# A change to a kernel

A Trainium2 kernel in raw Bass. Each change is traced through the code before it is run; then its result is given, and at the end why.

## The inputs

From the reference program:

~~~python
D_MODEL = 1024
BATCH = 1
SEQ = 512
DEPTH = 2
HEAD_DIM = 64
ROPE_THETA = 10000.0
NORM_EPS = 1e-6
BLOCK = 128
A_HEADS = 6
IDX_HEADS = 8
IDX_DIM = 64
TOPK_MAX = 256
B_GROUPS = ((128, 1), (512, 4), (2048, 16))
B_HEADS_PER_GROUP = 4
B_HEADS = B_HEADS_PER_GROUP * len(B_GROUPS)
C_HEADS = 8
C_KV_HEADS = 2
C_WINDOW = 128
N_BRANCHES = 3
D_FF = 4 * D_MODEL
IN_WIDTHS = (A_HEADS * HEAD_DIM, HEAD_DIM, HEAD_DIM,
             IDX_HEADS * IDX_DIM, IDX_DIM, IDX_HEADS,
             B_HEADS * HEAD_DIM, B_HEADS * HEAD_DIM, B_HEADS * HEAD_DIM,
             C_HEADS * HEAD_DIM, C_KV_HEADS * HEAD_DIM, C_KV_HEADS * HEAD_DIM,
             N_BRANCHES * D_MODEL)
IN_WIDTH = sum(IN_WIDTHS)
SB_HEADS = 4
MLA_HEADS = 4
RWKV_HEADS = 8
SB_WIDTH = SB_HEADS * HEAD_DIM
MLA_WIDTH = MLA_HEADS * HEAD_DIM
RWKV_WIDTH = RWKV_HEADS * HEAD_DIM
MIX_WIDTH = SB_WIDTH + MLA_WIDTH + RWKV_WIDTH
MLA_Q_LORA = 192
MLA_KV_LORA = 128
MLA_NOPE_DIM = 64
MLA_ROPE_DIM = 32
def setup_inputs(seed=0):
    out = dict(first_inputs(seed))
    for name, value in second_inputs(seed + 1).items():
        if name != "x":
            out[name + "_2"] = value
    return out
def setup_inputs(seed=0):
    import zlib
    import numpy as np
    out = dict(_drawn_inputs(seed))
    spreads = {}
    factors = {'idx_k_norm': 3.262,
     'sinks': 8.0,
     'mla_q_norm_2': 8.0,
     'mla_kv_norm_2': 8.0,
     'rwkv_w2_2': 3.809,
     'rwkv_a0_2': 6.695,
     'rwkv_gn_g_2': 8.0,
     'rwkv_gn_b_2': 8.0,
     'ffn_conv_b_2': 8.0}
    for name, (base, spread) in spreads.items():
        noise = np.random.default_rng([zlib.crc32(name.encode()), seed]).standard_normal(out[name].shape)
        drawn = base * np.exp(spread * noise) if base else spread * noise
        out[name] = __import__('jax').numpy.asarray(drawn.astype(out[name].dtype))
    for name, factor in factors.items():
        out[name] = (out[name] * factor).astype(out[name].dtype)
    return out
~~~

## The kernel

This version passes the check below. Parts that the changes do not touch are left out, as marked.

~~~python
from contextlib import ExitStack
import numpy as np
import concourse.bass as bass
from concourse import mybir
F32 = mybir.dt.float32
F32R = mybir.dt.float32r
I32 = mybir.dt.int32
ALU = mybir.AluOpType
ACT = mybir.ActivationFunctionType
AX_X = mybir.AxisListType.X
P = 128
L = 512
D = 1024
DC = D // P
TB = L // P
DEPTH = 2
HD = 64
A_HEADS, IDX_HEADS, B_GROUP_HEADS, C_HEADS = 6, 8, 4, 8
# ... lines 19 to 21 left out
NEG = -1.0e30
# ... lines 23 to 40 left out
P1_ATTN, P1_MLP, P1_IK, P1_SINK, P1_FINAL, P1_NSINK = 0, 8, 16, 17, 25, 40
# ... lines 42 to 46 left out
Q_LORA, NOPE, RD = 192, 64, 32
QW = NOPE + RD
# ... lines 49 to 67 left out
class Signal:
    def __init__(self, sem, base=0):
        self.sem, self.n, self.base = sem, 0, base
    def up(self, instruction, by=1):
        instruction.then_inc(self.sem, by)
        self.n += by
        return self.sem, self.base + self.n
class Banks:
    def __init__(self, start=0, count=8):
        self.fills, self.at, self.next, self.count = [start] * 8, {}, 0, count
    def plan(self, name):
        b = self.next
        self.next = (b + 1) % self.count
        self.fills[b] += 1
        self.at[name] = (b, self.fills[b], 0)
    def plan_body(self, names, times):
        at = []
        before = list(self.fills)
# ... lines 86 to 94 left out
def build(nc, d, debug=False, stop=None):
    ctx = ExitStack()
    with ctx:
# ... lines 98 to 104 left out
        def place(name, at, *shape, dt=F32):
            n = int(np.prod(shape))
            assert at >= 0 and at + n <= ROOM
            return nc.alloc_sbuf_tensor_at(name, [P, *shape], dt, offset=BASE + 4 * at)
        h = place("h", 0, DC, L)
        cst = place("cst", 4096, 4800)
        prm = place("prm", 8896, 200)
        small = place("small", 9096, 64)
        ctx.enter_context(nc.sbuf_tensor("fence", [P, ROOM], F32))
        ps = ctx.enter_context(nc.psum_tensor("ps", [P, 8, L], F32))
# ... lines 115 to 124 left out
        for turn, names in enumerate((SHARED + EVEN, SHARED + ODD)):
            sems = []
            own = [sem(f"{n}_{turn}") for n in ("act_own", "dve_own", "loaded")]
# ... lines 128 to 131 left out
        sems, full, read, landed, S, act_own, dve_own, loaded = sets[0]
        def close_block():
            nonlocal sems, full, read, landed, S, act_own, dve_own, loaded
            nums = [x.num for x in sems]
            assert sorted(nums) == list(range(min(nums), max(nums) + 1))
            sems, full, read, landed, S, act_own, dve_own, loaded = sets[1 if sems is sets[0][0] else 0]
            nc.gpsimd.sem_clear(range(min(nums), max(nums) + 1))
        ident = cst[:, C1_ID:C1_ID + P]
# ... lines 140 to 142 left out
        u_hi, u_lo = place("u_hi", 9160, DC, L, dt=F32R), place("u_lo", 13256, DC, L, dt=F32R)
        qk = place("qk", 34488, N_QK, L)
        av, bv = place("av", 48312, TB, HD), place("bv", 48568, TB, 12 * HD)
        cv, iw = place("cv", 51640, TB, 2 * HD), place("iw", 52152, TB, IDX_HEADS)
        cos, sin = place("cos", 52184, L)[:, :], place("sin", 52696, L)[:, :]
        four = place("four", 17352, 4, L)
        swp, ikn, iksq = four[:, 0:2, :], four[:, 2, :], four[:, 3, :]
# ... lines 150 to 154 left out
        def weight_room(tag, at, raws, width=2048, split_at=None):
# ... lines 156 to 162 left out
        W2 = weight_room("d", 39880, 2)
        def fetch_ahead(sy, raw, w, k, width):
            for j in range(2):
# ... lines 166 to 174 stand in the diff
                sy.sem_inc(landed[j], 16)
        def bank_to_fill(pe, jobs, name, it=None):
            b, n, per = jobs.at[name]
            if per:
                pe.wait_ge(read[b], it * per + (n - 1))
            elif n > 1:
                pe.wait_ge(read[b], n - 1)
            return b
        def bank_filled(eng, jobs, name, it=None):
            b, n, per = jobs.at[name]
            eng.wait_ge(full[b], it * per + n if per else n)
            return b
        def read_of(jobs, name, it=None):
            b, n, per = jobs.at[name]
            return read[b], (it * per + n if per else n)
        def norm_squares(act, wait_h, sq):
            for c in range(DC):
                if wait_h:
                    act.wait_ge(S["h_ready"], c + 1)
                if c >= 4:
                    act.wait_ge(S["sq_used"], c - 3)
                nc.scalar.activation(sq[:, c % 4, :], h[:, c, :], ACT.Square).then_inc(S["squared"], 1)
        def norm_sum(pe, jobs, name, sq):
            b = bank_to_fill(pe, jobs, name)
            for c in range(DC):
                pe.wait_ge(S["squared"], c + 1)
                m = nc.tensor.matmul(ps[:, b, :], ones, sq[:, c % 4, :], start=(c == 0), stop=(c == DC - 1))
                m.then_inc(full[b] if c == DC - 1 else S["sq_used"], 1)
        RSTD = ps[:, 7, :]
        token_cols = small[:, 44:44 + TB]
        flat = place("flat", 10696, TB, P)
        def token_sum(pe, b, c, sq):
            for tb in range(TB):
                m = nc.tensor.matmul(ps[:, b, 2 * tb:2 * tb + 2], sq[:, tb * P:(tb + 1) * P], ones[:, 0:2],
                                     start=(c == 0 and tb == 0), stop=(c == DC - 1), skip_group_check=True)
            return m
        def square_adds(pool, total, sq, count=DC - 1):
            for c in range(1, count):
                pool.wait_ge(S["squared"], c + 1)
                if c > 1:
                    pool.wait_ge(S["sq_used"], c - 1)
                nc.gpsimd.tensor_tensor(total, sq[:, 0, :] if c == 1 else total, sq[:, c % sq.shape[1], :], ALU.add)\
                  .then_inc(S["sq_used"], 1)
# ... lines 218 to 231 stand in the diff
                m = nc.tensor.transpose(RSTD[:, tb * P:(tb + 1) * P], flat[:, tb, :], ident)
            m.then_inc(S["turned"], 1)
        normed = place("normed", 13256, DC, L)
        def apply_and_low(dve, gain):
            for c in range(DC):
                nc.vector.scalar_tensor_tensor(normed[:, c, :], h[:, c, :], prm[:, gain + c:gain + c + 1], RSTD, ALU.mult, ALU.mult)\
                  .then_inc(S["normed"], 1)
                if c % 2 == 0 and c > 0:
                    low_part(dve, nc.vector, c - 1, S["u_lo_dve"])
            low_part(dve, nc.vector, DC - 1, S["u_lo_dve"])
        def split_normed(act, behind={}):
            for c in range(DC):
                act.wait_ge(S["normed"], c + 1)
                nc.scalar.activation(u_hi[:, c, :], normed[:, c, :], ACT.Copy).then_inc(S["u_hi"], 1)
                if c in behind:
                    behind[c]()
        def low_part(eng, ops, c, done):
            eng.wait_ge(S["u_hi"], c + 1)
# ... lines 250 to 255 stand in the diff
        def norm_inverse(dve, jobs, name, own, roots, r):
            b = bank_filled(dve, jobs, name)
            nc.vector.tensor_scalar(r, ps[:, b, :], 1.0 / D, 1e-6, ALU.mult, ALU.add).then_inc(read[b], 1)
            dve.wait_ge(S["root"], roots)
            dve.wait_ge(*own.up(nc.vector.reciprocal(r, r)))
        def norm_apply(dve, gain, r, x, dst=None, lo=False):
            for c in range(DC):
                if c >= 4 and dst is None:
                    dve.wait_ge(S["u_lo"], c - 3)
                nc.vector.scalar_tensor_tensor(x[:, c % 4, :] if dst is None else dst[:, c, :], h[:, c, :],
                                               prm[:, gain + c:gain + c + 1], r, ALU.mult, ALU.mult)\
                  .then_inc(S["normed"], 1)
# ... lines 268 to 271 left out
        def split_u_hi(act, x):
            for c in range(DC):
                act.wait_ge(S["normed"], c + 1)
                nc.scalar.activation(u_hi[:, c, :], x[:, c % 4, :], ACT.Copy).then_inc(S["u_hi"], 1)
        def lo_chunk(eng, x, c):
            eng.wait_ge(S["u_hi"], c + 1)
            eng.tensor_tensor(u_lo[:, c, :], x[:, c % 4, :], u_hi[:, c, :].bitcast(F32), ALU.subtract).then_inc(S["u_lo"], 1)
# ... lines 279 to 281 left out
        def split_w_hi(act, W, k, count, width=2048):
            raw, hi, lo = W
            nc.scalar.activation(hi[:, k % 2, 0:width], raw[:, k % raw.shape[1], 0:width], ACT.Copy).then_inc(S["w_hi"], 1)
        def split_w_lo(dve, W, k, count, width=2048):
            raw, hi, lo = W
            dve.wait_ge(S["w_hi"], count)
            nc.vector.tensor_tensor(lo[:, k % 2, 0:width], raw[:, k % raw.shape[1], 0:width],
                                    hi[:, k % 2, 0:width].bitcast(F32), ALU.subtract).then_inc(S["w_lo"], 1)
# ... lines 290 to 293 left out
        def arriving(pe, tiles):
            for c in range(DC):
                pe.wait_ge(S["u_hi"], c + 1)
                for out, w_hi, w_lo in tiles:
                    nc.tensor.matmul(out, w_hi[:, c, :], u_hi[:, c, :], start=(c == 0), stop=False)
                    nc.tensor.matmul(out, w_lo[:, c, :], u_hi[:, c, :], start=False, stop=False)
                wait_low(pe, c)
                ms = [nc.tensor.matmul(out, w_hi[:, c, :], u_lo[:, c, :], start=False, stop=(c == DC - 1)) for out, w_hi, w_lo in tiles]
            return ms
        def dense_tile(pe, jobs, name, W, k, half, first_wait=None, it=None, x=None, first=0):
# ... lines 304 to 355 left out
        def fetch_next2(sy, layer, room):
# ... lines 357 to 359 left out
            for i in range(AHEAD):
                to = WP_raw[:, i, :].rearrange("p (k c) -> p k c", c=256)
                cols = lambda k, at, n: (d["w2"][layer:layer + 1, k, :, 0:2048]
# ... lines 363 to 377 left out
        jobs = Banks()
# ... lines 379 to 484 left out
        for layer in range(DEPTH):
            VPAIR = [i for i, k in enumerate(SLABS) if k >= S1_V][0::2]
            of_slab = lambda k: [t for t in (2 * k, 2 * k + 1) if k < S1_V and t < N_QK and t not in SHARED_TILE.values()]
            TILES = [t for k in SLABS for t in of_slab(k)]
# ... lines 489 to 541 left out
            with nc.Block() as block:
# ... lines 543 to 554 left out
                def _(pe, jobs=jobs):
                    def tile(i, *ts):
                        bs = [bank_to_fill(pe, jobs, ("t", t)) for t in ts]
                        tiles = [(ps[:, b, :], *(w.rearrange("p (k c) -> p k c", c=256)[:, :, t % 2 * P:(t % 2 + 1) * P]
                                                 for w in (WA_hi[:, i % 3, :], WA_lo[:, i % 4, :]))) for b, t in zip(bs, ts)]
                        if ts[0] == 0:
                            ms = arriving(pe, tiles)
                        else:
                            out, w_hi, w_lo = tiles[0]
                            ms = [product3(out, w_hi[:, c, :], w_lo[:, c, :], u_hi[:, c, :], u_lo[:, c, :], c == 0, c == DC - 1)
# ... lines 565 to 609 left out
                def _(act, jobs=jobs):
                    act.sem_inc(S["w_hi"], AHEAD)
# ... lines 612 to 621 left out
                    def index(b, hp):
                        for e in range(2):
# ... lines 624 to 627 left out
                            nc.scalar.activation(rel[:, e, 0:(b + 1) * P], ps[:, bank, 0:(b + 1) * P], ACT.Relu,
                                                 scale=HD ** -0.5).then_inc(read[bank], 1)
                    for i, k in enumerate(SLABS):
                        if i in VPAIR:
# ... lines 632 to 637 left out
                            for tb in range(TB):
# ... lines 639 to 641 left out
                                else:
# ... lines 643 to 646 left out
                                    nc.scalar.activation(iw[:, tb, :], ps[:, b, at + 3 * HD:at + 3 * HD + IDX_HEADS], ACT.Copy,
                                                         scale=IDX_HEADS ** -0.5).then_inc(read[b], 1)
# ... lines 649 to 766 left out
            FIRST = 1024
# ... lines 768 to 796 left out
            MIN_AT, DEN_AT, INV_AT, SINK_AT, PART_AT = 0, 8, 16, 24, 32
# ... lines 798 to 800 left out
            with nc.Block() as block:
# ... lines 802 to 809 left out
                def _(pe, jobs=jobs):
# ... lines 811 to 838 left out
                    def turn(k):
                        x, w = exps(k)
                        n = w // P
                        for part, cs in enumerate(turned(k)):
                            last, mine = cs[-1] // n, heads_of_dve(k)
# ... lines 844 to 889 left out
                def _(act, jobs=jobs):
                    for s0, s1, s2, s3, s4 in steps():
                        if s1 is not None:
# ... lines 893 to 897 left out
                            for e in range(2):
                                nc.scalar.activation(x[:, e, 0:w], x[:, e, 0:w], ACT.Exp, bias=per_unit(MIN_AT, k)[:, e:e + 1],
                                                     scale=-1.0, accum_out=per_unit(DEN_AT, k)[:, e:e + 1]).then_inc(S["exped"], 1)
                        if s4 is not None:
                            k = s4
                            bank = bank_filled(act, jobs, ("o", k))
                            tile, cols = o_place(units[k])
# ... lines 905 to 923 left out
                def _(dve, jobs=jobs):
# ... lines 925 to 927 left out
                    for s0, s1, s2, s3, s4 in steps():
                        if s0 is not None:
# ... lines 930 to 942 left out
                            for part, m in enumerate(mask):
                                n = m.shape[1]
                                for e in range(2):
                                    bank = bank_filled(dve, jobs, ("logits", k, part, e))
                                    out = (mn if br == "A" else part1 if part else part0)[:, e:e + 1]
                                    i = nc.vector.tensor_tensor_reduce(out=x[:, e, part * L:part * L + n], in0=ps[:, bank, 0:n], in1=m,
                                                                       scale=-(HD ** -0.5), scalar=-NEG, op0=ALU.add, op1=ALU.min,
# ... lines 950 to 956 left out
                            elif br == "C":
                                sink = slice(2 * j, 2 * j + 2)
                                dve.wait_ge(*own.up(nc.vector.tensor_tensor(mn, part0, prm[:, P1_NSINK:P1_NSINK + C_HEADS][:, sink],
                                                                            ALU.min)))
                                nc.vector.tensor_tensor(per_unit(SINK_AT, k), mn, prm[:, P1_SINK:P1_SINK + C_HEADS][:, sink],
                                                        ALU.add).then_inc(S["row_min"], 1)
                            else:
                                dve.sem_inc(S["row_min"], 1)
                        if s4 is not None:
                            k = s4
                            bank = bank_filled(dve, jobs, ("o", k))
                            tile, cols = o_place(units[k])
                            dve.wait_ge(S["o_kept"], k + 1)
                            nc.vector.tensor_tensor(o_lo[:, tile, cols], ps[:, bank, 0:P], o_hi[:, tile, cols].bitcast(F32),
                                                    ALU.subtract).then_inc(read[bank], 1)
# ... lines 972 to 975 left out
                        if s1 is not None:
# ... lines 977 to 988 left out
                            if k == len(units) - 1:
                                dve.wait_ge(S["first_hi"], 1)
                                nc.vector.tensor_tensor(WC[2][:, 0, 0:FIRST], WC[0][:, 0, 0:FIRST], WC[1][:, 0, 0:FIRST].bitcast(F32),
                                                        ALU.subtract)
# ... lines 993 to 995 left out
            BR = {0: (0, 3), 1: (3, 2), 2: (5, 4)}
            jobs = Banks(start=1)
# ... lines 998 to 1004 stand in the diff
                return ("gate", j // 2, 1) if j % 2 == 0 else ("branch", j // 2, 2)
            with nc.Block() as block:
                @block.sync
                def _(sy, jobs=jobs):
# ... lines 1009 to 1011 left out
                    banks_counted(sy)
# ... lines 1013 to 1020 left out
                def _(pe, jobs=jobs):
                    for it in range(DC // 2):
                        for q in range(2):
                            for j in range(3):
# ... lines 1025 to 1029 left out
                                for c in range(DC):
                                    m = product3(ps[:, b, :], w_hi[:, c, :], w_lo[:, c, :], u_hi[:, c, :], u_lo[:, c, :],
# ... lines 1032 to 1039 left out
                                                 o_lo[:, t0 + c, :], c == 0, c == n - 1)
                                m.then_inc(full[b], 1)
                    for n in range(DC):
# ... lines 1043 to 1055 stand in the diff
                    nc.scalar.activation(WC[1][:, 0, FIRST:SLOT], WC[0][:, 0, FIRST:SLOT], ACT.Copy).then_inc(S["w_hi"], 1)
                    act.wait_ge(landed[1], 16)
                    split_w_hi(act, WC, 1, 2, SLOT)
                    with act.Fori(0, DC // 2) as it:
                        for q in range(2):
# ... lines 1061 to 1068 left out
                            nc.scalar.activation(m_hi[:, bass.ds(it * 2 + q, 1), :].rearrange("p a c -> p (a c)"), gtmp[:, 0, :],
                                                 ACT.Copy).then_inc(S["m_hi"], 1)
                            act.wait_ge(landed[1], it * 32 + 16 * (q + 2))
                            split_w_hi(act, WC, 1, None, SLOT)
                    nc.scalar.activation(small[:, 40:41], ones[:, 0:1], ACT.Sqrt)
# ... lines 1074 to 1079 stand in the diff
                    for k in range(2, N_WO):
                        act.wait_ge(landed[k % 2], 16 * ((N_MERGE + k) // 2 + 1))
                        b, n, _ = jobs.at["wo", 2 * (k - 2) + 1]
                        act.wait_ge(full[b], n)
                        split_w_hi(act, WC, k, None, SLOT)
                        squares(2 * k - 4, 2 * k - 3)
                    squares(4)
# ... lines 1087 to 1094 stand in the diff
                @block.vector
                def _(dve, jobs=jobs):
                    dve.sem_inc(S["gated"], 1)
                    dve.sem_inc(S["m_lo"], 1)
                    dve.wait_ge(S["w_hi"], 1)
                    nc.vector.tensor_tensor(WC[2][:, 0, FIRST:SLOT], WC[0][:, 0, FIRST:SLOT], WC[1][:, 0, FIRST:SLOT].bitcast(F32),
                                            ALU.subtract).then_inc(S["w_lo"], 1)
                    split_w_lo(dve, WC, 1, 2, SLOT)
                    with dve.Fori(0, DC // 2) as it:
                        for q in range(2):
# ... lines 1105 to 1115 left out
                            nc.vector.tensor_tensor(gtmp[:, 0, :], gtmp[:, 0, :], gtmp[:, 1, :], ALU.add).then_inc(dve_own, 1)
                            dve.wait_ge(*read_of(jobs, ("branch", q, 2), it))
                            dve.wait_ge(dve_own, it * 2 + (q + 1))
                            nc.vector.tensor_tensor(gtmp[:, 0, :], gtmp[:, 0, :], gtmp[:, 2, :], ALU.add).then_inc(S["gated"], 1)
                            n = it * 2 + (q + 1)
                            dve.wait_ge(S["m_hi"], n)
                            t = bass.ds(it * 2 + q, 1)
                            nc.vector.tensor_tensor(m_lo[:, t, :].rearrange("p a c -> p (a c)"), gtmp[:, 0, :],
# ... lines 1124 to 1132 stand in the diff
                        dve.sem_inc(S["h_ready"], 1)
                        if n in (1, 3):
                            split_w_lo(dve, WC, n // 2, N_MERGE + n // 2 + 3, SLOT)
# ... lines 1136 to 1152 stand in the diff
            jobs.plan("sum")
            with nc.Block() as block:
                @block.sync
                def _(sy, jobs=jobs):
# ... lines 1157 to 1163 stand in the diff
                        for j in range(2):
                            sy.wait_ge(S["w_lo"], it * 2 + (j - 1))
# ... lines 1166 to 1172 stand in the diff
                        for c in (slice(0, C1_ID), slice(C2_CAUSAL, C2_SIN)):
                            sy.dma_start(cst[:, c], d["cst2"][:, c]).then_inc(loaded, 16)
                        for to, frm in ((slice(0, 96), slice(0, 96)), (slice(96, P), slice(64, 96))):
                            sy.dma_start(cst[to, C2_SIN:N_C2], d["cst2"][frm, C2_SIN:N_C2]).then_inc(loaded, 16)
# ... lines 1177 to 1189 stand in the diff
                            dense_tile(pe, jobs, ("up", t), WF, t // 2, t % 2, it=hf)
                        for k in range(HF // 2 - hf):
                            pe.wait_ge(S["w_lo"], hf * NS + (HF // 2 + k + 1))
                            w_hi, w_lo = (w[:, k % 2, :].rearrange("p (k c) -> p k c", c=D) for w in WF[1:])
                            for c in range(2):
                                t = 2 * k + c
                                pe.wait_ge(S["hidden_kept"], hf * HF + (t + 1))
                                for n in range(DC):
                                    b = jobs.at["down", n][0]
                                    if t == 0:
                                        bank_to_fill(pe, jobs, ("down", n), hf)
                                    f = slice(n * P, (n + 1) * P)
                                    m = product3(ps[:, b, :], w_hi[:, c, f], w_lo[:, c, f], hid_hi[:, row(t), :],
                                                 hid_lo[:, row(t), :], t == 0, t == HF - 1)
                                    if t == HF - 1:
                                        m.then_inc(full[b], 1)
                            if k < HF // 2 - 1:
                                m.then_inc(S["slab_used"], 1)
                    pe.wait_ge(S["w_lo"], 2 * NS)
                    pe.wait_ge(S["hidden_kept"], 2 * HF)
                    for n in range(DC):
                        b = jobs.at["down", n][0]
                        f = slice(n * P, (n + 1) * P)
                        for t in range(HF - 2, HF):
                            w_hi, w_lo = (w[:, t // 2 % 2, :].rearrange("p (k c) -> p k c", c=D) for w in WF[1:])
                            m = product3(ps[:, b, :], w_hi[:, t % 2, f], w_lo[:, t % 2, f], hid_hi[:, row(t), :], hid_lo[:, row(t), :],
                                         False, t == HF - 1)
                        m.then_inc(full[b], 1)
                    b = bank_to_fill(pe, jobs, "sum")
                    pe.wait_ge(S["sq_used"], DC - 3)
                    token_sum(pe, b, 0, sq_sum)
                    for c in (DC - 2, DC - 1):
# ... lines 1222 to 1228 stand in the diff
                    elif k == -1:
                        for b in range(8):
                            eng.wait_ge(full[b], hf * per_half[b] + before[b])
                    elif k < HF // 2:
                        b, n, per = jobs.at["up", 2 * k + 1]
                        eng.wait_ge(full[b], hf * per + n)
                    else:
                        eng.wait_ge(S["slab_used"], hf * (HF // 2 - 1) + (k - HF // 2 + 2))
                @block.scalar
                def _(act, jobs=jobs):
                    act.sem_inc(S["w_hi"], AHEAD)
                    for hf in range(2):
                        def split(k):
                            if AHEAD * (hf == 0) <= k < NS:
                                act.wait_ge(landed[k % 2], hf * (8 * NS) + 16 * (k // 2 + 1))
# ... lines 1244 to 1257 stand in the diff
                        for k in range(HF // 2 + 2, NS):
                            split(k)
                    nc.scalar.activation(small[:, 40:41], ones[:, 0:1], ACT.Sqrt)
                    for i in range(AHEAD):
                        (next_hi if layer < DEPTH - 1 else next_hi2)(act, i)
                    for c in range(DC):
                        act.wait_ge(S["h_ready"], c + 1)
                        nc.scalar.activation(squares8[:, c, :], h[:, c, :], ACT.Square).then_inc(S["squared"], 1)
                    token_root(act, jobs, "sum")
# ... lines 1267 to 1274 stand in the diff
                            nc.gpsimd.tensor_tensor(WF[2][:, k % 2, :], WF[0][:, k % 2, :], WF[1][:, k % 2, :].bitcast(F32),
                                                    ALU.subtract).then_inc(S["w_lo"], 1)
# ... lines 1277 to 1283 left out
                        nc.gpsimd.tensor_copy(i4[HD:P, :, 0, :], i4[HD:P, :, 1, :]).then_inc(S["k_ready"], 1)
                        pool.wait_ge(S["k_ready"], 1)
# ... lines 1286 to 1308 stand in the diff
                        for n in range(DC):
                            b = bank_filled(dve, jobs, ("down", n), hf)
                            nc.vector.tensor_tensor(h[:, n, :], h[:, n, :], ps[:, b, :], ALU.add).then_inc(read[b], 1)
# ... lines 1312 to 1318 stand in the diff
        cq = place("cq", IN2 + 3072, 2, L)
        ckv = place("ckv", IN2 + 4096, L)[:, :]
# ... lines 1321 to 1326 left out
        o2_hi, o2_lo = u_hi, u_lo
        asig, wsig = place("asig", 29640, PAIRS, L), place("wsig", 31688, PAIRS, L)
        mq, mk = place("mq", 17352, MLA_HEADS, L), place("mk", 19400, MLA_HEADS, L)
        mv = place("mv", 21448, TB, MLA_HEADS * HD)
# ... lines 1331 to 1337 left out
        before = place("before", 15304, PAIRS, L)[:, :, :]
# ... lines 1339 to 1341 left out
        def prm_col(c):
            return prm[:, c:c + 1]
        def apply_kept(c):
            nc.vector.scalar_tensor_tensor(h[:, c, :], h[:, c, :], small[:, NORM_GAIN + c:NORM_GAIN + c + 1], RSTD,
                                           ALU.mult, ALU.mult).then_inc(S["normed"], 1)
        def shifted_low(eng, ops, c, done):
            eng.wait_ge(S["ln_out"], c + 1)
            ops.tensor_tensor(u_lo[:, c, :], h[:, c, :], u_hi[:, c, :].bitcast(F32), ALU.subtract).then_inc(done, 1)
        for layer in range(DEPTH):
            SLABS = SLABS2
            TILES = [2 * k + half for k in SLABS for half in range(2) if 2 * k + half != T2_KRS]
# ... lines 1353 to 1380 left out
            with nc.Block() as block:
# ... lines 1382 to 1404 left out
                def _(pe, jobs=jobs):
                    for n, t in enumerate(TILES):
# ... lines 1407 to 1410 left out
                        bs = [bank_to_fill(pe, jobs, ("t", TILES[x])) for x in ns]
                        cols = [slice(TILES[x] % 2 * P, (TILES[x] % 2 + 1) * P) for x in ns]
                        tiles = [(ps[:, b, :], *(w.rearrange("p (k c) -> p k c", c=256)[:, :, f]
                                                 for w in (WP_hi[:, i % 2, :], WP_lo[:, i % 3, :]))) for b, f in zip(bs, cols)]
                        if n == 0:
                            ms = arriving(pe, tiles)
                        else:
                            ms = [product3(out, w_hi[:, c, :], w_lo[:, c, :], u_hi[:, c, :], u_lo[:, c, :], c == 0, c == DC - 1)
# ... lines 1419 to 1465 left out
                    act.sem_inc(S["w_hi"], AHEAD)
# ... lines 1467 to 1587 left out
            FIRST = 1024
# ... lines 1589 to 1620 left out
            ROW_MIN, ROW_DEN, ROW_INV = 0, 8, 16
# ... lines 1622 to 1637 left out
            with nc.Block() as block:
                @block.tensor
                def _(pe, jobs=jobs):
                    for what, a in STEPS:
                        if what == "Z":
                            for g, cs in ZGROUPS.items():
                                bs = [bank_to_fill(pe, jobs, ("z", 2 * a + e, g)) for e in range(2)]
# ... lines 1645 to 1723 left out
                def _(act, jobs=jobs):
                    own = Signal(act_own)
                    for what, a in STEPS:
# ... lines 1727 to 1761 left out
                        if what == "E":
                            for e in range(2):
                                act.wait_ge(*read_of(jobs, ("G", a, e)))
                                nc.scalar.activation(logits_of(a, e), logits_of(a, e), ACT.Exp, bias=per_pair(ROW_MIN, a)[:, e:e + 1],
                                                     scale=-1.0, accum_out=per_pair(ROW_DEN, a)[:, e:e + 1]).then_inc(S["exped"], 1)
# ... lines 1767 to 1802 left out
                def _(dve, jobs=jobs):
# ... lines 1804 to 1806 left out
                    for what, a in STEPS:
# ... lines 1808 to 1841 left out
                        if what == "G":
                            w = unit(a)[2]
                            for e in range(2):
# ... lines 1845 to 1848 left out
                                nc.vector.tensor_tensor_reduce(out=logits_of(a, e), in0=ps[:, b, 0:w],
                                                               in1=cst[:, C2_CAUSAL + L - w:C2_CAUSAL + L],
                                                               scale=-(QW ** -0.5), scalar=-NEG, op0=ALU.add, op1=ALU.min,
# ... lines 1852 to 2471 left out
                            dense_tile(pe, jobs, ("up", j), W2, j, 1, it=it)
# ... lines 2473 to 2476 left out
                        dense_tile(pe, jobs, ("up", f"t{j}"), W2, j, 1)
# ... lines 2478 to 2565 left out
                    pool.sem_inc(S["hidden_kept"], 1)
# ... lines 2567 to 2758 left out
    cols = (r(sb, 512) + r(mla, Q_LORA) + r(kr, RD) + z * 32 + r(mla + Q_LORA, P)
            + z * 64 + r(kr + RD // 2, RD // 2) + r(kr, RD // 2) + z * 32 + r(rw, 14 * P))
# ... lines 2761 to 2808 left out
    prm = np.zeros((DEPTH, P, N_P1), np.float32)
# ... lines 2810 to 2820 left out
    prm = np.zeros((DEPTH, P, N_P2), np.float32)
    for l in range(DEPTH):
        for n, at in (("rwkv_mu", P2_MU), ("rwkv_w0", P2_W0), ("rwkv_a0", P2_A0), ("rwkv_k_k", P2_KK), ("rwkv_k_a", P2_KA),
                      ("rwkv_r_k", P2_RK), ("rwkv_gn_g", P2_GNG), ("rwkv_gn_b", P2_GNB), ("mla_kv_norm", P2_KVN),
                      ("ln1_g", P2_LN1G), ("ln1_b", P2_LN1B), ("ln2_g", P2_LN2G), ("ln2_b", P2_LN2B),
                      ("ffn_conv_w", P2_CW), ("ffn_conv_b", P2_CB)):
# ... lines 2827 to 2845 left out
~~~

## The check

Each version is built for the chip and then run in the instruction-level simulator with its race detector on. The run must end, and the outputs must be finite and agree with the reference within bounds. A version can fail by a data race, a semaphore race, a deadlock, NaN or inf, wrong values, a read of memory that it has not written, or a refusal by the build. The simulator fills memory that was never written with NaN and refuses most reads of bytes that still belong to an earlier tile.

## Change 1, to the kernel above

~~~diff
--- before.py
+++ after.py
@@ -166,9 +166,10 @@
                 sy.dma_start(raw[:, j, 0:width], w[bass.ds(layer, 1), k + j, :, 0:width].rearrange("a p c -> p (a c)"))\
                   .then_inc(S["ahead"], 16)
             sy.wait_ge(S["ahead"], 32)
-        def banks_counted(sy):
+        def banks_counted(sy, but=None):
             for b in range(8):
-                sy.sem_inc(read[b], 1)
+                if b != but:
+                    sy.sem_inc(read[b], 1)
                 sy.sem_inc(full[b], 1)
         def come_ahead(sy):
             for j in range(2):
@@ -218,14 +219,14 @@
         def token_root(act, jobs, name):
             act.wait_ge(*read_of(jobs, name))
             nc.scalar.activation(token_cols, token_cols, ACT.Sqrt).then_inc(S["root"], 1)
-        def token_inverse(dve, jobs, name, own, roots=1, eps=1e-6):
+        def token_inverse(dve, jobs, name, own, roots=1, eps=1e-6, flat=flat):
             b = bank_filled(dve, jobs, name)
             nc.vector.tensor_scalar(token_cols, ps[:, b, 0:2 * TB:2], 1.0 / D, eps, ALU.mult, ALU.add).then_inc(read[b], 1)
             dve.wait_ge(S["root"], roots)
             dve.wait_ge(*own.up(nc.vector.reciprocal(token_cols, token_cols)))
             nc.vector.tensor_copy(flat[:, :, :], token_cols.unsqueeze(2).to_broadcast([P, TB, P])).then_inc(S["spread"], 1)
-        def token_turn(pe, last_read=None):
-            pe.wait_ge(S["spread"], 1)
+        def token_turn(pe, last_read=None, spread=1):
+            pe.wait_ge(S["spread"], spread)
             if last_read is not None:
                 pe.wait_ge(*last_read)
             for tb in range(TB):
@@ -250,6 +251,11 @@
             ops.tensor_tensor(u_lo[:, c, :], normed[:, c, :], u_hi[:, c, :].bitcast(F32), ALU.subtract).then_inc(done, 1)
         def wait_low(pe, c):
             pe.wait_ge(S["u_lo_dve" if c % 2 else "u_lo"], c // 2 + 1)
+        def gain_hi(act, gain, c):
+            nc.scalar.activation(u_hi[:, c, :], h[:, c, :], ACT.Copy, scale=prm[:, gain + c:gain + c + 1]).then_inc(S["u_hi"], 1)
+        def gain_lo(dve, gain, c):
+            nc.vector.scalar_tensor_tensor(u_lo[:, c, :], h[:, c, :], prm[:, gain + c:gain + c + 1], u_hi[:, c, :].bitcast(F32),
+                                           ALU.mult, ALU.subtract).then_inc(S["u_lo"], 1)
         def norm_root(act, jobs, name, r):
             act.wait_ge(*read_of(jobs, name))
             nc.scalar.activation(r, r, ACT.Sqrt).then_inc(S["root"], 1)
@@ -998,7 +1004,7 @@
             jobs.plan_body([(w, q, j) for q in range(2) for w in ("gate", "branch") for j in range(3)], DC // 2)
             for n in range(DC):
                 jobs.plan(("wo", n))
-            jobs.plan("sum")
+            last_wo = jobs.at["wo", DC - 1][0]
             N_C = N_MERGE + N_WO
             sq_sum = place("sq_sum", 19912, L)[:, :]
             def merge_last(j):
@@ -1043,13 +1049,6 @@
                         if n % 2 == 0:
                             pe.wait_ge(S["w_lo"], N_MERGE + n // 2 + 1)
                         dense_tile(pe, jobs, ("wo", n), WC, n // 2, n % 2, S["m_lo"] if n == 0 else None, x=(m_hi, m_lo), first=1)
-                    b = bank_to_fill(pe, jobs, "sum")
-                    pe.wait_ge(S["sq_used"], DC - 2)
-                    token_sum(pe, b, 0, sq_sum)
-                    pe.wait_ge(S["squared"], DC)
-                    token_sum(pe, b, DC - 1, four[:, (DC - 1) % 4, :]).then_inc(full[b], 1)
-                    token_turn(pe, read_of(jobs, max((jobs.at["wo", n][1], ("wo", n)) for n in range(DC)
-                                                     if jobs.at["wo", n][0] == 7)[1]))
                 @block.scalar
                 def _(act, jobs=jobs):
                     act.wait_ge(landed[0], 16)
@@ -1074,6 +1073,7 @@
                     def squares(*chunks):
                         for c in chunks:
                             act.wait_ge(S["h_ready"], c + 1)
+                            gain_hi(act, P1_MLP, c)
                             if c >= 4:
                                 act.wait_ge(S["sq_used"], max(c - 4, 1))
                             nc.scalar.activation(four[:, c % 4, :], h[:, c, :], ACT.Square).then_inc(S["squared"], 1)
@@ -1087,8 +1087,7 @@
                     act.wait_ge(S["ahead"], 16 * AHEAD)
                     for k in range(AHEAD):
                         split_w_hi(act, WF, k, None)
-                    squares(5, 6, 7)
-                    token_root(act, jobs, "sum")
+                    squares(5, 6)
                 @block.gpsimd
                 def _(pool):
                     square_adds(pool, sq_sum, four)
@@ -1124,9 +1123,7 @@
                                                     m_hi[:, t, :].rearrange("p a c -> p (a c)").bitcast(F32), ALU.subtract)\
                               .then_inc(S["m_lo"], 1)
                             split_w_lo(dve, WC, 1, it * 4 + (2 * q + 4), SLOT)
-                    own = Signal(dve_own)
-                    own.n = DC
-                    for n in range(DC):
+                    for n in range(DC - 1):
                         b = bank_filled(dve, jobs, ("wo", n))
                         nc.vector.tensor_tensor(h[:, n, :], h[:, n, :], ps[:, b, :], ALU.add).then_inc(read[b], 1)
                         dve.wait_ge(*read_of(jobs, ("wo", n)))
@@ -1136,17 +1133,23 @@
                         if n == 5:
                             for k in range(AHEAD):
                                 split_w_lo(dve, WF, k, N_C + k + 1)
-                    token_inverse(dve, jobs, "sum", own)
+                        for c in ([n - 1] if 0 < n < DC - 2 else [n - 1, n] if n else []):
+                            dve.wait_ge(S["u_hi"], c + 1)
+                            gain_lo(dve, P1_MLP, c)
             close_block()
             HF = FF1 // 2
             hid_hi, hid_lo = place("hid_hi", 17352, HF, L, dt=F32R), place("hid_lo", 25544, HF, L, dt=F32R)
             hid = place("hid", 33736, 2, L)
             NS = HF
-            sq_sum = hid[:, 0, :]
+            first_sq, sq_sum = sq_sum, hid[:, 0, :]
+            root, root_flat = place("root", 48000, L)[:, :], place("root_flat", 48512, TB, P)
             LATE = 4 if layer < DEPTH - 1 else 12
             def row(t):
                 return (t + LATE) % HF
             jobs = Banks(start=1)
+            jobs.next = (last_wo + 1) % 8
+            jobs.plan("up_sum")
+            jobs.plan("up_root")
             before = list(jobs.fills)
             jobs.plan_body([("up", t) for t in range(HF)] + [("down", n) for n in range(DC)], 2)
             per_half = [(jobs.fills[b] - before[b]) // 2 for b in range(8)]
@@ -1157,7 +1160,7 @@
                     def fetch(k, j):
                         sy.dma_start(WF[0][:, j, :], d["w1"][bass.ds(layer, 1), bass.ds(k, 1), :, 0:2048]
                                      .rearrange("a b p c -> p (a b c)")).then_inc(landed[j], 16)
-                    banks_counted(sy)
+                    banks_counted(sy, but=last_wo)
                     sy.sem_inc(S["slab_used"], 1)
                     come_ahead(sy)
                     with sy.Fori(1, NS) as it:
@@ -1166,7 +1169,7 @@
                             fetch(it * 2 + (S1_UP + j), j)
                     room = S["slab_used"], 1 + (HF // 2 - 1) + (5 if layer < DEPTH - 1 else 6)
                     if layer < DEPTH - 1:
-                        sy.wait_ge(S["normed"], DC)
+                        sy.wait_ge(S["u_lo"], 1)
                         sy.wait_ge(*room)
                         fetch_next(sy, layer + 1)
                     else:
@@ -1177,13 +1180,39 @@
                         fetch_next2(sy, 0, room)
                 @block.tensor
                 def _(pe, jobs=jobs):
+                    def first_tiles(tiles, hf):
+                        for c in range(DC):
+                            last = hf == 0 and c == DC - 1
+                            if last:
+                                pe.wait_ge(S["u_hi"], 1)
+                            for out, w_hi, w_lo in tiles:
+                                nc.tensor.matmul(out, w_hi[:, c, :], u_hi[:, c, :], start=(c == 0), stop=False)
+                                nc.tensor.matmul(out, w_lo[:, c, :], u_hi[:, c, :], start=False, stop=False)
+                            if last:
+                                pe.wait_ge(S["u_lo"], 1)
+                            ms = [nc.tensor.matmul(out, w_hi[:, c, :], u_lo[:, c, :], start=False, stop=(c == DC - 1))
+                                  for out, w_hi, w_lo in tiles]
+                            if hf == 0 and c == DC - 3:
+                                b = bank_to_fill(pe, jobs, "up_sum")
+                                token_sum(pe, b, 0, first_sq)
+                                pe.wait_ge(S["part_hi"], 1)
+                                token_sum(pe, b, DC - 1, four[:, (DC - 1) % 4, :]).then_inc(full[b], 1)
+                        return ms
+                    def turn_root():
+                        b = bank_to_fill(pe, jobs, "up_root")
+                        pe.wait_ge(S["spread"], 1)
+                        for tb in range(TB):
+                            m = nc.tensor.transpose(ps[:, b, tb * P:(tb + 1) * P], root_flat[:, tb, :], ident)
+                        m.then_inc(full[b], 1)
                     for hf in range(2):
                         pe.wait_ge(S["w_lo"], hf * NS + 1)
                         bs = [bank_to_fill(pe, jobs, ("up", t), hf) for t in range(2)]
                         w_hi, w_lo = (w[:, 0, :].rearrange("p (k c) -> p k c", c=256) for w in WF[1:])
                         cols = [slice(t * P, (t + 1) * P) for t in range(2)]
-                        for b, m in zip(bs, arriving(pe, [(ps[:, b, :], w_hi[:, :, f], w_lo[:, :, f]) for b, f in zip(bs, cols)])):
+                        for b, m in zip(bs, first_tiles([(ps[:, b, :], w_hi[:, :, f], w_lo[:, :, f]) for b, f in zip(bs, cols)], hf)):
                             m.then_inc(full[b], 1)
+                        if hf == 0:
+                            turn_root()
                         for t in range(2, HF):
                             if t % 2 == 0:
                                 pe.wait_ge(S["w_lo"], hf * NS + (t // 2 + 1))
@@ -1222,7 +1251,7 @@
                         pe.wait_ge(S["squared"], c + 1)
                         m = token_sum(pe, b, c, squares8[:, c, :])
                     m.then_inc(full[b], 1)
-                    token_turn(pe, read_of(jobs, ("down", 7), 1))
+                    token_turn(pe, read_of(jobs, next(("down", n) for n in range(DC) if jobs.at["down", n][0] == 7), 1), spread=2)
                 def slab_done(eng, jobs, k, hf):
                     if k == -2:
                         eng.wait_ge(S["slab_used"], hf * (HF // 2 - 1) + 1)
@@ -1244,14 +1273,19 @@
                                 slab_done(act, jobs, k - 2, hf)
                                 split_w_hi(act, WF, k, None)
                         if hf == 0:
-                            split_normed(act)
+                            act.wait_ge(S["part_lo"], 1)
+                            gain_hi(act, P1_MLP, DC - 1)
+                            nc.scalar.activation(four[:, (DC - 1) % 4, :], h[:, DC - 1, :], ACT.Square).then_inc(S["part_hi"], 1)
+                            token_root(act, jobs, "up_sum")
                         split(0)
                         split(1)
                         for t in range(HF):
-                            b = bank_filled(act, jobs, ("up", t), hf)
-                            act.wait_ge(S["hid_sq"], hf * HF + (t + 1))
-                            nc.scalar.activation(hid[:, t % 2, :], ps[:, b, :], ACT.Relu).then_inc(read[b], 1)
+                            b = jobs.at["up", t][0]
                             act.wait_ge(S["relu_kept"], hf * HF + (t + 1))
+                            if hf * HF + t >= 2:
+                                act.wait_ge(S["hidden_kept"], hf * HF + t - 1)
+                            nc.scalar.activation(hid[:, t % 2, :], ps[:, b, :], ACT.Square).then_inc(read[b], 1)
+                            act.wait_ge(*read_of(jobs, ("up", t), hf))
                             nc.scalar.activation(hid_hi[:, row(t), :], hid[:, t % 2, :], ACT.Copy).then_inc(S["m_hi"], 1)
                             if t % 2 == 1:
                                 split(t // 2 + 2)
@@ -1267,8 +1301,6 @@
                 @block.gpsimd
                 def _(pool):
                     pool.sem_inc(S["w_lo"], AHEAD)
-                    for c in range(0, DC, 2):
-                        low_part(pool, nc.gpsimd, c, S["u_lo"])
                     for hf in range(2):
                         for k in range(AHEAD * (hf == 0), NS):
                             pool.wait_ge(S["w_hi"], hf * NS + (k + 1))
@@ -1286,23 +1318,29 @@
                     square_adds(pool, sq_sum, squares8, DC - 2)
                 @block.vector
                 def _(dve, jobs=jobs):
-                    dve.sem_inc(S["hid_sq"], 2)
-                    apply_and_low(dve, P1_MLP)
+                    own = Signal(dve_own)
+                    nc.vector.tensor_tensor(h[:, DC - 1, :], h[:, DC - 1, :], ps[:, last_wo, :], ALU.add).then_inc(read[last_wo], 1)
+                    dve.wait_ge(read[last_wo], 1)
+                    dve.sem_inc(S["part_lo"], 1)
+                    dve.wait_ge(S["u_hi"], 1)
+                    gain_lo(dve, P1_MLP, DC - 1)
                     if layer == DEPTH - 1:
                         x = prm[:, P1_FINAL:P1_FINAL + DC]
                         nc.vector.tensor_tensor(small[:, NORM_SHIFT:NORM_SHIFT + DC], x, x, ALU.subtract)
                         nc.vector.tensor_copy(small[:, NORM_GAIN:NORM_GAIN + DC], prm[:, P1_FINAL:P1_FINAL + DC])\
                           .then_inc(S["kept_prm"], 1)
+                    token_inverse(dve, jobs, "up_sum", own, flat=root_flat)
+                    b = bank_filled(dve, jobs, "up_root")
+                    nc.vector.tensor_copy(root, ps[:, b, :]).then_inc(read[b], 1)
+                    dve.wait_ge(*read_of(jobs, "up_root"))
                     for hf in range(2):
                         for t in range(HF):
-                            dve.wait_ge(*read_of(jobs, ("up", t), hf))
-                            x = hid[:, t % 2, :]
-                            nc.vector.tensor_tensor(x, x, x, ALU.mult).then_inc(S["relu_kept"], 1)
+                            b = bank_filled(dve, jobs, ("up", t), hf)
+                            x, z = hid[:, t % 2, :], ps[:, b, :]
+                            nc.vector.scalar_tensor_tensor(z, z, 0.0, root, ALU.max, ALU.mult).then_inc(S["relu_kept"], 1)
                             dve.wait_ge(S["m_hi"], hf * HF + (t + 1))
                             nc.vector.tensor_tensor(hid_lo[:, row(t), :], x, hid_hi[:, row(t), :].bitcast(F32), ALU.subtract)\
                               .then_inc(S["hidden_kept"], 1)
-                            dve.wait_ge(S["hidden_kept"], hf * HF + (t + 1))
-                            dve.sem_inc(S["hid_sq"], 1)
                         if hf == 1:
                             for i in range(AHEAD):
                                 (next_lo if layer < DEPTH - 1 else next_lo2)(dve, i)
@@ -1312,7 +1350,7 @@
                             if hf == 1:
                                 dve.wait_ge(*read_of(jobs, ("down", n), hf))
                                 dve.sem_inc(S["h_ready"], 1)
-                    token_inverse(dve, jobs, "sum", Signal(dve_own))
+                    token_inverse(dve, jobs, "sum", own, roots=2)
             close_block()
         IN2 = ROOM - 12288
         sbqk, sbv = place("sbqk", IN2, 4, L), place("sbv", IN2 + 2048, TB, SB_HEADS * HD)
~~~

### Trace

1. Hunks in order.
- `banks_counted` can skip `read[but]`.
- `token_inverse` takes `flat`; `token_turn` takes a `spread` count.
- New `gain_hi` (ACT, `h*g` into `u_hi`) and `gain_lo` (DVE, into `u_lo`).
- Merge block: job "sum" goes and `last_wo` is kept. PE loses `token_sum`/`token_turn`. ACT adds `gain_hi` and squares chunks 0..6 only. DVE adds wo 0..6 only and runs `gain_lo`.
- MLP block: new `first_sq`, `root` (48000), `root_flat` (48512), jobs "up_sum" and "up_root".
- SP skips `read[last_wo]` and waits on `u_lo` instead of `normed`.
- PE gets `first_tiles`, `turn_root`, `spread=2`.
- ACT handles chunk 7 and squares out of PSUM. Pool loses `low_part`.
- DVE adds wo 7, builds `root`, applies relu times root in PSUM, uses `roots=2`.

2. Merge block: can the new `u_hi` waits close a cycle? DVE runs `gain_lo` for c=0..4 at n=1..5 and c=5,6 at n=6, seven chunks. ACT runs split k=2, squares 0,1, split k=3, squares 2,3, square 4, the WF splits, squares 5,6.
- n=1: `h_ready` is 2, the k=2 split needs `full` of wo 1, then `gain_hi(0)` gives `u_hi` 1.
- n=3: `h_ready` is 4, split k=3 is released by wo 3, `u_hi` reaches 3.
- n=5: DVE waits for `w_hi` from the WF splits, which follow `squares(4)`; that needs `h_ready` 5 and `sq_used` 1, both given.
- n=6: `h_ready` 7 lets `u_hi` reach 7.
PE's `w_lo` for wo 4 and wo 6 comes at n=1 and n=3. Every wait is met.

3. `square_adds` with count 7 runs c=1..6, needs `squared` up to 7 and sums chunks 0..6. ACT gives exactly 7. Slot reuse: c=4 and c=5 wait `sq_used` 1, c=6 waits 2, the adds that read slots 0, 1 and 2.

4. Does `gain_hi` overwrite `u_hi` while gate matmuls read it? It follows `h_ready` c+1, which follows `full` of wo c. The Trainium skill, "TensorE: Matmul & The Clock Gate", states that matmuls start and end in program order, so all gate products are complete. `gain_lo` waits `u_hi` c+1 and inherits that order.

5. Wo 7 crosses the block edge: `ps[:, last_wo, :]` is read at the top of the MLP DVE stream with no wait, and `full[last_wo]` is raised unwaited before `close_block()`. The printed lines show no semaphore here; the order has to come from the end of `nc.Block()`, whose code is not printed. The unchanged `token_turn` at the end of the MLP block raises `turned` as PE's last act before `close_block()` too, and the removed `apply_and_low` read `RSTD` with no wait at all. The kernel therefore already needs the edge to complete PE work. `first_sq` and `u_hi`/`u_lo` chunks 0..6 cross the same edge.

6. Banks. `plan_body` is left out; with round-robin, 12 body jobs put wo 0..7 on 4,5,6,7,0,1,2,3, so `last_wo`=3. Then "up_sum" is bank 4 (n=2), "up_root" bank 5 (n=2), up t starts at 6, down n starts at 6, "sum" is bank 6. With HF=16 there are 24 jobs, 3 per bank.
- Up 5 on bank 3 waits `read[3]` ≥ 1. SP skips that increment, so only DVE's add meets it.
- Up 6 on bank 4 waits `read[4]` ≥ 2: SP's count plus `token_inverse`. Up 7 on bank 5 waits for the `root` copy likewise.
- Bank 7 is last filled by down 1, which the new `next(...)` picks for `token_turn`.
- `before` is taken after the two new plans, so `slab_done(-1)` counts them.
The eight down jobs cover all banks for any offset, so `next` always finds one.

7. Start of the MLP block, in dependency order: DVE add, `read[3]` wait, `part_lo`; ACT `gain_hi(7)` (`u_hi` 1), Square (`part_hi`); DVE `gain_lo` (`u_lo` 1). PE at c=5 waits `part_hi` and fills bank 4. DVE `tensor_scalar` raises `read[4]` to 2, ACT Sqrt gives `root` 1, DVE reciprocal, `own` 1, `spread` 1. PE at c=7 has `u_hi` and `u_lo`, then `turn_root`. No link waits on a later one. Whether `part_hi` and `part_lo` are in this semaphore set and unused by `next_hi`/`next_lo` is decided in lines left out.

8. Accumulation groups: "up_sum" opens with `start` in bank 4 while up 0 and 1 are open in banks 6 and 7. The Trainium skill, "PSUM — Partial Sum Buffer", limits the clearing of written-bits to the bank written. `token_sum` sets `start` only at c=0, tb=0, and the second call accumulates on bits set by the first.

9. Aliases. `four[:, 3, :]` is words 18888..19400, `hid_hi` row 3; `first_sq` is 19912..20424, row 5. With LATE=4, row 5 is written at t=1 after `relu_kept` 2, which follows the `up_root` copy and so both `token_sum` calls. Row 3 comes at t=15. With LATE=12 the rows come at t=9 and t=7, later than that copy too. `flat` (10696) lies inside `u_hi`; it is now written only after "sum", once all up matmuls are complete. `root` and `root_flat` take 48000..49024, inside the former `qk`/`av`/`bv` area. The places of WF, `squares8` and the next-layer fetches are left out. Those fetches wait `slab_used` from the second half's down phase, after the last read of `root`.

10. Hidden loop, g = hf*16+t. DVE waits `full`, rewrites `z` in PSUM, raises `relu_kept`. ACT waits `relu_kept` g+1, squares into `hid[t%2]`, raises `read[b]`, waits on it, then copies to `hid_hi`. DVE waits `m_hi` g+1 before reading `hid`. At g=2 ACT waits `hidden_kept` 1, the subtraction of g=0 that read slot 0; at g=31 it waits 30, g=29 on slot 1. PE, DVE and ACT take each bank in turn through `full`, `relu_kept`, `read`. The refill has `start` at its first matmul, so DVE's write leaves nothing behind.

11. Operands. The `scalar_tensor_tensor` has one PSUM tensor input, an fp32 PSUM output, and `root` in SBUF, written and waited on by `read_of("up_root")`. `gain_hi` uses a `[P,1]` pointer scale; the Trainium skill, "ScalarE: Activation LUTs", allows per-partition scale on ACTIVATE. `gain_lo` has all inputs from partition 0.

12. Second norm. `root` reaches 2, `own` 2 and `spread` 2 only through the "sum" chain, matching the new constants. The rewrite of `token_cols` follows `full` of "sum", long after `spread` 1. SP's `u_lo` ≥ 1 covers both reads of `prm[P1_MLP]` in this block, since `gain_lo` follows `u_hi`.

13. Values. `root_flat[p, tb, j]` is the inverse RMS of token tb*128+p; the transpose puts it in column tb*128+p on every partition. The per-token factor is positive and commutes with the matmul, so (max(z,0)·r)² equals relu(z·r)². The sum covers chunks 0..6 plus chunk 7.

14. Forecast. No printed line shows a race, a cycle or a wrong count. The riskiest new access is DVE's read of `ps[:, last_wo, :]` across the block edge; its refill is closed by `banks_counted(sy, but=last_wo)` with `.then_inc(read[last_wo], 1)`. The open points are the unseen placement of WF against 48000..49024 and the unseen semaphore names. The version is expected to pass.

Verdict before the run: it passes the check (chance of passing: 77 in 100).

### Result

The version passed the check.

## Why change 1 passed

A near version read memory that it had not written, or went out of bounds:

~~~text
RuntimeError: Attempt to read data for sbuf tensor first_sq_5407 (id: 58) accessed memory that's potentially conflicting with
  - sq_sum_3997 (line 108, 
~~~

From that version to this one:

~~~diff
--- before.py
+++ after.py
@@ -1142,7 +1142,6 @@
             hid = place("hid", 33736, 2, L)
             NS = HF
-            sq_sum = hid[:, 0, :]
+            first_sq, sq_sum = sq_sum, hid[:, 0, :]
             root, root_flat = place("root", 48000, L)[:, :], place("root_flat", 48512, TB, P)
-            first_sq = place("first_sq", 19912, L)[:, :]
             LATE = 4 if layer < DEPTH - 1 else 12
             def row(t):
~~~

The most fragile new access is PE's `token_sum(pe, b, 0, first_sq)`. It reads the sum of squares of chunks 0..6, which Pool wrote one block earlier with `square_adds(pool, sq_sum, four)` into `place("sq_sum", 19912, L)`.

The line `first_sq, sq_sum = sq_sum, hid[:, 0, :]` keeps it right. It saves the handle of that same tensor before `sq_sum` is rebound, so writer and reader use one tensor.

The near version instead called `place("first_sq", 19912, L)`, a second tensor over words 19912..20424 that no instruction writes. The message names the pair: a read of `first_sq_5407` conflicting with `sq_sum_3997`. The rule comes from the check and the message, not from a skill page: the simulator refuses most reads of bytes that still belong to another tensor. The address is the same in both versions, so the near version would likely read the right data on a chip (not run).

The bytes must also survive until the read. They are `hid_hi` row 5 (17352 + 5·512 = 19912), written at t=1 with LATE=4 and t=9 with LATE=12. That write follows `relu_kept`, which DVE raises only after `dve.wait_ge(*read_of(jobs, "up_root"))`, and so after both `token_sum` calls. The simulator pass settles nothing about the chip.

The trace in hindsight. No step's conclusion was found false. Step 5 wrongly calls the `token_turn` at the end of the MLP block unchanged: the diff gives that call a new `last_read` and `spread=2`, though its raise of `turned` stays the same. Steps 2, 7, 9 and 10 carried the forecast, and their counts and addresses recount correctly.

The trace missed the risk that the near version shows. Steps 5 and 9 checked `first_sq` for ordering and aliasing, but never asked under which tensor its bytes were written. Step 14 named `ps[:, last_wo, :]` as the riskiest access instead.

Step 5 rested on the unprinted block end and step 6 on the left-out `plan_body`. Step 7 rested on unseen semaphore names and step 9 on the unseen places of WF and `squares8`. The pass settles these doubts for the simulator only.

To carry over. When a change moves a read into a later block, check that it uses the handle of the tensor that was written, not a new tensor placed at the same offset. Also check that no overlapping tensor is written before the read.
